# A change to a kernel

A Trainium2 kernel in raw Bass. Each change is traced through the code before it is run; then its result is given, and at the end why.

## The inputs

From the reference program:

~~~python
D_MODEL = 1024
BATCH = 1
SEQ = 1024
DEPTH = 1
MLA_HEADS = 8
MLA_Q_LORA = 256
MLA_KV_LORA = 128
MLA_NOPE_DIM = 64
MLA_ROPE_DIM = 32
MLA_V_DIM = 64
ROPE_THETA = 10000.0
Q_BLOCK = 128
SC_DIM = 256
SC_WIDTH = 3
SSD_HEADS = 4
SSD_HEAD_DIM = 64
SSD_GROUPS = 2
SSD_STATE = 128
SSD_CONV_WIDTH = 4
SSD_CHUNK = 128
FFN_DIM = 2816
FFN_CONV_WIDTH = 3
NORM_EPS = 1e-6
MLA_QK_DIM = MLA_NOPE_DIM + MLA_ROPE_DIM
MLA_OUT = MLA_HEADS * MLA_V_DIM
SSD_DIM = SSD_HEADS * SSD_HEAD_DIM
SSD_CONV_DIM = SSD_DIM + 2 * SSD_GROUPS * SSD_STATE
SSD_IN = SSD_DIM + SSD_CONV_DIM + SSD_HEADS
IN_WIDTHS = (MLA_Q_LORA, MLA_KV_LORA, MLA_ROPE_DIM, SC_DIM, SC_DIM, SC_DIM, SSD_IN)
IN_SPLITS = tuple(int(v) for v in np.cumsum(IN_WIDTHS)[:-1])
D_IN = sum(IN_WIDTHS)
D_MIX = MLA_OUT + SC_DIM + SSD_DIM
N_HEADS_A = 4
HEAD_DIM_A = 64
W_A = N_HEADS_A * 2 * HEAD_DIM_A
N_HEADS_B = 4
HEAD_DIM_B = D_MODEL // 8
W_B = N_HEADS_B * HEAD_DIM_B
CONV_W = 4
MLSTM_CHUNK = 64
EPS = 1e-6
def setup_inputs(seed=0):
    out = dict(first_inputs(seed))
    for name, value in second_inputs(seed + 1).items():
        if name != "x":
            out[name + "_2"] = value
    return out
def setup_inputs(seed=0):
    import zlib
    import numpy as np
    out = dict(_drawn_inputs(seed))
    spreads = {}
    factors = {'norm_ffn_pre': 2.82,
     'norm_ffn_post': 11.037,
     'mla_q_norm': 8.0,
     'mla_kv_norm': 8.0,
     'ssd_conv_b': 7.781,
     'ssd_dt_bias': 22.368,
     'ssd_norm': 30.112,
     'norm_a_2': 111.666,
     'norm_b_2': 96.828,
     'ssd_a_log': 8.0,
     'ffn_conv_b': 4.972,
     'norm_post_2': 13.955}
    for name, (base, spread) in spreads.items():
        noise = np.random.default_rng([zlib.crc32(name.encode()), seed]).standard_normal(out[name].shape)
        drawn = base * np.exp(spread * noise) if base else spread * noise
        out[name] = __import__('jax').numpy.asarray(drawn.astype(out[name].dtype))
    for name, factor in factors.items():
        out[name] = (out[name] * factor).astype(out[name].dtype)
    return out
~~~

## The kernel

This version passes the check below. Parts that the changes do not touch are left out, as marked.

~~~python
from contextlib import ExitStack, contextmanager
import numpy as np
import concourse.bass as bass
from concourse import mybir
ALU = mybir.AluOpType
ACT = mybir.ActivationFunctionType
AX = mybir.AxisListType
F32 = mybir.dt.float32
F32R = mybir.dt.float32r
BF16 = mybir.dt.bfloat16
I32 = mybir.dt.int32
P = 128
S = 1024
D = 1024
KT = D // P
TT = S // P
HALF = 512
# ... lines 18 to 29 left out
STAGE_GROUPS = [("x", TT), ("in", 18), ("krot", 1), ("cols", 1), ("ssd", 2 * 11), ("mla", 11 * MLA_HEADS),
                ("out", KT), ("ffn_first", 4), ("ffn", 12 * (FFN_PAIRS - 1)), ("ffn_last", 8),
                ("diff", 22 * DIFF_HEADS), ("gates", 2), ("mlstm", 17 * ML_HEADS),
                ("merge", 4 * KT), ("out2", KT), ("y", TT)]
def starts(stages):
    at, out = 0, {}
    for name, n in stages:
        out[name] = at
        at += n
# ... lines 39 to 46 stand in the diff
          ("merged", 8)]
SPLIT0, _ = starts(SPLITS)
VECTORS = [("norm_mix_pre", 8), ("norm_mix_post", 8), ("norm_ffn_pre", 8), ("norm_ffn_post", 8),
           ("norm_pre_2", 8), ("norm_post_2", 8), ("mla_q_norm", 2), ("mla_kv_norm", 1),
# ... lines 51 to 56 left out
def program(nc, wts, x_in, pos, vec_in, sq_in, aug_in, lam_in, y_out):
    spill = nc.dram_tensor("x_spill", (P, KT * S), F32).ap()
    with ExitStack() as ctx:
# ... lines 60 to 64 left out
        def sem(name):
            return ctx.enter_context(nc.semaphore(name))
        X = at("X", 0, [P, KT, S])
        RAW = at("RAW", 32, [P, KT, S])
        HH = at("HH", 64, [P, KT, S], F32R)
        HL = at("HL", 96, [P, KT, S], F32R)
        WR = at("WR", 128, [P, 2, KT * P])
        WH = at("WH", 136, [P, 2, KT * P], F32R)
        WL = at("WL", 144, [P, 2, KT * P], F32R)
        SQ = at("SQ", 152, [P, 2, S])
        RS = at("RS", 160, [P, S])
        T = at("T", 164, [P, 2, S])
# ... lines 77 to 148 left out
        OUT2 = at("OUT2", 172, [P, KT, S])
# ... lines 150 to 152 left out
        PO = ctx.enter_context(nc.psum_tensor("PO", [P, 2, HALF], F32))
        POf = PO[:, :, :].rearrange("p a n -> p (a n)")
# ... lines 155 to 158 left out
        w_used = sem("w_used")
        zero_set = sem("zero_set")
        g_ready = sem("g_ready")
# ... lines 162 to 165 left out
        x_loaded = [sem(f"x_loaded{i}") for i in range(TT)]
        consts_ready = sem("consts_ready")
# ... lines 168 to 173 stand in the diff
        xbc_ready = sem("xbc_ready")
        rows_act, rows_dve = sem("rows_act"), sem("rows_dve")
# ... lines 176 to 183 left out
        m_neg, m_exp, m_prob = sem("m_neg"), sem("m_exp"), sem("m_prob")
        t_ready = sem("t_ready")
        t_free = sem("t_free")
        pv_half, att_free = sem("pv_half"), sem("att_free")
        out_act, out_dve = sem("out_act"), sem("out_dve")
# ... lines 189 to 195 stand in the diff
        d_neg, d_exp, d_prob, d_tready, d_tfree, d_half = (sem(n) for n in (
            "d_neg", "d_exp", "d_prob", "d_tready", "d_tfree", "d_half"))
        d_o, d_sq, d_root, d_y = (sem(n) for n in ("d_o", "d_sq", "d_root", "d_y"))
# ... lines 199 to 203 left out
        m_mn, m_me, m_dd, m_e, m_pp, m_used, m_acc, m_abs, m_h, m_sq, m_root, m_y = (
            sem(n) for n in ("m_mn", "m_me", "m_dd", "m_e", "m_pp", "m_used", "m_acc", "m_abs",
                             "m_h", "m_sq", "m_root", "m_y"))
        g_sig, g_prod, g_done = sem("g_sig"), sem("g_prod"), sem("g_done")
        o2_act, o2_dve, x_back = sem("o2_act"), sem("o2_dve"), sem("x_back")
        y_act, y_dve = sem("y_act"), sem("y_dve")
# ... lines 210 to 216 stand in the diff
            return vec[:, VEC0[name] + k:VEC0[name] + k + 1]
        class Groups:
            def __init__(self, stage, i=0, stride=0, first=0):
                self.base, self.i, self.stride = GROUP0[stage] + first, i, stride
                assert stride % 2 == 0
            def slot(self, k):
                return (self.base + k) % 2
            def psum(self, k):
                return PG[:, self.slot(k), :]
            def before(self, pe, k):
                n = (self.base + k) // 2
                if n or not isinstance(self.i, int):
                    pe.wait_ge(g_free[self.slot(k)], self.i * (self.stride // 2) + n)
            def ready(self, eng, k):
                eng.wait_ge(g_ready, self.i * self.stride + (self.base + k + 1))
            def free(self, k):
                return g_free[self.slot(k)]
            def wait_free(self, eng, k):
                eng.wait_ge(g_free[self.slot(k)],
                            self.i * (self.stride // 2) + ((self.base + k) // 2 + 1))
        class Steps:
# ... lines 238 to 244 left out
            def loop(self, start, end, per):
                n0 = self.n
                with self.eng.Fori(start, end) as i:
                    self.off = i * per - start * per
                    yield i
                assert self.n - n0 == per, (self.n - n0, per)
# ... lines 251 to 261 stand in the diff
                for c in range(comps):
                    q, k = operands(c)
                    n = k0 + comps * t + c
                    g.before(pe, n)
                    for h in range(t // 4 + 1):
                        end = min((h + 1) * HALF, (t + 1) * P)
                        pe.matmul(g.psum(n)[:, h * HALF:end], q[:, t * P:(t + 1) * P],
                                  k[:, h * HALF:end], start=True, stop=end != (t + 1) * P)
                    pe.matmul(g.psum(n)[:, t * P:(t + 1) * P], identb[:, :], aheadb[:, :],
                              start=False, stop=True).then_inc(g_ready, 1)
# ... lines 272 to 335 left out
        def _(pool):
            pool.memset(zero[:, :], 0.0).then_inc(zero_set, 1)
            pool.wait_ge(zero_set, 1)
            def split(i, s, reused):
                pool.wait_ge(w_loaded[s], 16 * i + 16)
                if reused:
                    pool.wait_ge(w_used, 2 * i + s)
                pool.tensor_tensor(WH[:, s, :], WR[:, s, :], zero[:, :].to_broadcast([P, KT * P]),
                                   ALU.add).then_inc(w_hi, 1)
# ... lines 345 to 354 left out
        def _(pe):
            for semaphore in PRIMED["pe"]:
                pe.sem_inc(semaphore, 1)
            def product(out, blocks, first=None):
                for h in range(2):
                    cut = slice(h * HALF, (h + 1) * HALF)
                    for n, (slot, b, hi, lo) in enumerate(blocks):
# ... lines 362 to 367 left out
                        m = pe.matmul(out[:, cut], WL[:, slot, w], hi[:, cut], start=False, stop=last)
                return m
            def unit(stage, k, i=0, stride=0):
                pe.wait_ge(w_split, i * stride + (UNIT0[stage] + k + 1))
                return unit_slot(stage, k)
            def projection(stage, g, k, u, hi, lo, i=0, stride=0):
                slot = unit(stage, u, i, stride)
# ... lines 375 to 380 stand in the diff
                    pe.wait_ge(n_sq, t0 + k + 1)
                    for h in range(2):
                        m = pe.matmul(PO[:, h, :], ones, SQ[:, k % 2, h * HALF:(h + 1) * HALF],
                                      start=k == 0, stop=k == tiles - 1)
                        if h == 1:
                            m.then_inc(n_sq_used, 1)
            def wait_split(name):
                pe.wait_ge(s_lo, SPLIT0[name] + dict(SPLITS)[name])
            def turn(out, src, g=None, k=None):
                for t in range(TT):
                    m = pe.transpose(out[:, t * P:(t + 1) * P], src[:, t * P:(t + 1) * P], ident)
# ... lines 392 to 394 left out
            for t in range(TT):
                pe.wait_ge(x_loaded[t], 16)
# ... lines 397 to 404 stand in the diff
            g = Groups("krot")
            pe.wait_ge(krot_t, 1)
            g.before(pe, 0)
            for h in range(2):
                m = pe.matmul(g.psum(0)[:, h * HALF:(h + 1) * HALF], rope_sum,
                              RAW[:, 3, h * HALF:(h + 1) * HALF], start=True, stop=True)
            m.then_inc(g_ready, 1)
# ... lines 412 to 414 left out
            turn(g.psum(0), DR[:, :]).then_inc(g_ready, 1)
            pe.wait_ge(xbc_ready, 6)
            for grp in range(2):
                g = Groups("ssd", first=11 * grp)
                g.before(pe, 0)
                turn(g.psum(0), XBC[:, grp, :]).then_inc(g_ready, 1)
                for hh in range(2):
# ... lines 422 to 426 left out
                    m.then_inc(g_ready, 1)
                def scores(j):
# ... lines 429 to 434 left out
                    m.then_inc(g_ready, 1)
# ... lines 436 to 459 left out
            with pe.Fori(0, MLA_HEADS // 2) as i:
                g = Groups("mla", i, 22)
                for hh in range(2):
                    slot = unit("mla", hh, i, 2)
# ... lines 464 to 467 left out
                    product(g.psum(2 * hh + 1), [(slot, 2, KNH[:, 0, :], KNL[:, 0, :])])\
                        .then_inc(g_ready, 1)
                for hh in range(2):
                    pe.wait_ge(kv_cp, 2 * i + (hh + 1))
                    g.before(pe, 4 + hh)
                    turn(g.psum(4 + hh), KV[:, hh, :]).then_inc(g_ready, 1)
                def scores(t, hh):
# ... lines 475 to 480 left out
                    pe.matmul(g.psum(n)[:, t * P:(t + 1) * P], identb[:, :], aheadb[:, :],
                              start=False, stop=True).then_inc(g_ready, 1)
# ... lines 483 to 505 left out
                for t in range(TT):
# ... lines 507 to 509 left out
                            scores(t + 1, hh)
                    if t == 3 or t == 7:
# ... lines 512 to 525 stand in the diff
                    projection("ffn", g, k + n, u + n, HH, HL, i, stride)
            def down(g, k, u, pair, i=0, stride=0):
                pe.wait_ge(f_lo, 2 * pair + 2)
                for m in range(DOWN):
                    if m % 4 == 0:
                        slot = unit("ffn", u + m // 4, i, stride)
                    g.before(pe, k + m)
                    last = product(g.psum(k + m), [(slot, 2 * (m % 4) + b, GH[:, b, :], GL[:, b, :])
# ... lines 534 to 540 stand in the diff
                gate_up(g, 0, 4, i, 6)
                down(g, 2, 6, i, i, 6)
                gate_up(g, 10, 8, i, 6)
            g = Groups("ffn_last")
            down(g, 0, 4 + 6 * (FFN_PAIRS - 1), FFN_PAIRS - 1)
            norm("ffn_post")
            norm("pre2")
            wait_split("pre2")
            pe.wait_ge(aug_set, 1)
            with pe.Fori(0, DIFF_HEADS) as i:
# ... lines 551 to 555 left out
                turn(g.psum(4), DVT[:, :]).then_inc(g_ready, 1)
# ... lines 557 to 567 left out
                m.then_inc(g_ready, 1)
# ... lines 569 to 572 left out
            turn(g.psum(1), GR[:, :]).then_inc(g_ready, 1)
            with pe.Fori(0, ML_HEADS // 2) as i:
                g = Groups("mlstm", i, 34)
                for hh in range(2):
# ... lines 577 to 581 left out
                    turn(g.psum(o + 5), MVT[:, :]).then_inc(g_ready, 1)
                    pe.wait_ge(m_sel, head + 1)
                    for n in range(2):
# ... lines 585 to 589 left out
                        m.then_inc(g_ready, 1)
                    pe.wait_ge(m_q, 2 * head + 2)
                    pe.wait_ge(m_vop, head + 1)
                    def scores(j):
# ... lines 594 to 599 left out
                        m.then_inc(g_ready, 1)
# ... lines 601 to 616 left out
                    g.before(pe, o + 16)
                    for h in range(2):
# ... lines 619 to 645 stand in the diff
                m.then_inc(g_ready, 1)
        @block.scalar
        def _(act):
# ... lines 649 to 663 stand in the diff
                    act.wait_ge(s_raw, t0 + k + 1)
                    raw = RAW[:, k, :] if name in ("mix", "y", "merged") else T[:, (t0 + k) % 2, :]
                    act.activation(hi[:, k, :], raw, ACT.Copy).then_inc(s_hi, 1)
            act.wait_ge(consts_ready, 1)
            g = Groups("x")
            for t in range(0, TT, 2):
                g.ready(act, t)
                act.activation(X[:, :, t * P:(t + 1) * P], g.psum(t).rearrange("p (k n) -> p k n", k=KT),
                               ACT.Copy).then_inc(g.free(t), 1)
# ... lines 673 to 678 left out
            for k in range(4):
                g.ready(act, k)
                act.activation(RAW[:, k, :], g.psum(k), ACT.Copy).then_inc(g.free(k), 1)
            for j in range(2):
# ... lines 683 to 686 left out
                else:
                    act.wait_ge(s_lo, 8)
                act.activation(T[:, 0, :], g.psum(k), ACT.Copy).then_inc(g.free(k), 1)
# ... lines 690 to 695 left out
            for j in range(6):
                k = 12 + j
                g.ready(act, k)
                act.activation(XBC[:, j, :], g.psum(k), ACT.Identity, bias=v("ssd_conv", 5 * j + 4),
                               scale=v("ssd_conv", 5 * j + 3)).then_inc(in_act, 1)
                g.wait_free(act, k)
                act.activation(XBC[:, j, :], XBC[:, j, :], ACT.Silu).then_inc(xbc_ready, 1)
            def log1p_rows(base, rows, n_dve):
                act.wait_ge(rows_dve, n_dve + 1)
                act.activation(rows[:, 1, :], rows[:, 1, :], ACT.Exp, scale=-1.0).then_inc(rows_act, 1)
# ... lines 706 to 717 left out
                g = Groups("ssd", first=11 * grp)
# ... lines 719 to 739 left out
            with act.Fori(0, MLA_HEADS // 2) as i:
                g = Groups("mla", i, 22)
                for hh in range(2):
                    g.ready(act, 2 * hh + 1)
                    act.activation(KV[:, hh, :], g.psum(2 * hh + 1), ACT.Copy).then_inc(kv_cp, 1)
# ... lines 745 to 747 left out
                    act.sem_inc(g.free(2 * hh + 1), 1)
                def exp(t, hh):
# ... lines 750 to 754 left out
                    act.sem_inc(g.free(6 + 2 * t + hh), 1)
                def evacuate_pair(t, hh):
                    for q in range(t // 4 + 1):
# ... lines 758 to 762 left out
                        act.activation(PTB[:, hh, 4 * q:4 * q + m, (t % 4) * P:(t % 4 + 1) * P],
                                       PT[:, n % 2, 0:m * P].rearrange("p (b n) -> p b n", b=m),
                                       ACT.Copy).then_inc(t_free, 1)
# ... lines 766 to 771 left out
                        exp(t + 1, 0)
                        exp(t + 1, 1)
# ... lines 774 to 789 stand in the diff
                if isinstance(j, int):
                    return vec[:, c + 16 * j:c + 16 * j + 1]
                return vec[:, bass.ds(16 * j + c, 1)]
            def tile(g, k, pair, x):
                tile_no = 2 * pair + x
                for part, buf in ((0, VG), (1, VU)):
# ... lines 796 to 798 left out
                    act.activation(buf[:, :], g.psum(k + part), ACT.Identity,
                                   bias=ffn_vec(part, 3, pair, x),
                                   scale=ffn_vec(part, 2, pair, x)).then_inc(f_act, 1)
# ... lines 802 to 804 left out
            def hi(pair, x, downs):
# ... lines 806 to 809 left out
                act.activation(GH[:, x, :], PRD[:, :], ACT.Copy).then_inc(f_hi, 1)
            g = Groups("ffn_first")
            tile(g, 0, 0, 0)
            hi(0, 0, None)
            tile(g, 2, 0, 1)
            hi(0, 1, None)
            with act.Fori(1, FFN_PAIRS) as i:
                g = Groups("ffn", i, 12, first=-12)
                tile(g, 0, i, 0)
# ... lines 819 to 829 stand in the diff
            act.wait_ge(lam_prod, 1)
            act.activation(cols[:, 8:10], cols[:, 8:10], ACT.Exp).then_inc(lam_exp, 1)
            act.wait_ge(spilled, 16)
            act.wait_ge(aug_k, 1)
            for rows, c in ((slice(64, 66), 0), (slice(0, 2), 1)):
# ... lines 835 to 837 left out
            with act.Fori(0, DIFF_HEADS) as i:
# ... lines 839 to 841 left out
                act.activation(DK[64:128, 1, :], g.psum(1)[64:128, :], ACT.Copy).then_inc(d_k, 1)
                act.wait_ge(d_k, i + 1)
                act.sem_inc(g.free(1), 1)
                g.ready(act, 2)
                act.activation(DVT[:, :], g.psum(2), ACT.Copy).then_inc(d_v, 1)
                act.wait_ge(d_v, i + 1)
                act.sem_inc(g.free(2), 1)
# ... lines 849 to 851 left out
                def exp(t):
                    act.wait_ge(d_neg, i * TT + (t + 1))
                    for c in range(2):
                        act.activation(DP[:, t % 2, c, 0:(t + 1) * P],
                                       g.psum(5 + 2 * t + c)[:, 0:(t + 1) * P], ACT.Exp,
                                       bias=cols[:, 4 + 2 * (t % 2) + c:5 + 2 * (t % 2) + c],
                                       scale=0.125,
# ... lines 859 to 861 left out
                        act.sem_inc(g.free(5 + 2 * t + c), 1)
                evacuate(act, exp, DPT, i, d_tready, d_tfree, d_half)
                primed(act, d_half, 2 * i + 2)
                act.activation(SQ[:, 0, :], POf, ACT.Square).then_inc(d_sq, 1)
                act.wait_ge(d_sq, i + 1)
                act.activation(DO[:, :], POf, ACT.Copy).then_inc(d_o, 1)
# ... lines 868 to 877 left out
            act.activation(GROWS[:, 0, :], g.psum(0)[32:36, :], ACT.Identity,
                           bias=vec[32:36, gb:gb + 1]).then_inc(g.free(0), 1)
            log1p_rows(1, GROWS, 2)
            with act.Fori(0, ML_HEADS // 2) as i:
                g = Groups("mlstm", i, 34)
                for hh in range(2):
                    o, head = 17 * hh, 2 * i + hh
                    primed(act, m_y, head)
                    for n, buf in ((0, MQ), (1, MK)):
                        g.ready(act, o + n)
                        c = VEC0["ml_conv"] + 4 * n + 8 * hh + 3
                        act.activation(MC[:, :], g.psum(o + n), ACT.Copy,
                                       scale=vec[:, bass.ds(16 * i + c, 1)]).then_inc(m_conv, 1)
# ... lines 891 to 894 left out
                    act.activation(MVT[:, :], g.psum(o + 2), ACT.Copy).then_inc(m_v, 1)
                    act.wait_ge(m_v, head + 1)
                    act.sem_inc(g.free(o + 2), 1)
# ... lines 898 to 902 left out
                    act.activation(MN[:, :], g.psum(o + 6), ACT.Copy).then_inc(m_mn, 1)
                    act.wait_ge(m_mn, head + 1)
                    act.sem_inc(g.free(o + 6), 1)
# ... lines 906 to 908 left out
                    act.sem_inc(g.free(o + 7), 1)
# ... lines 910 to 916 left out
                    act.activation(SQ[:, 0, :], MH[:, :], ACT.Square).then_inc(m_sq, 1)
                    g.ready(act, o + 16)
                    act.activation(RS[:, :], g.psum(o + 16), ACT.Sqrt, bias=v("eps"),
                                   scale=1.0 / P).then_inc(m_root, 1)
                    act.wait_ge(m_root, head + 1)
                    act.sem_inc(g.free(o + 16), 1)
            split("y", YH)
            with act.Fori(0, KT // 2) as i:
                g = Groups("merge", i, 8)
                for n in range(2):
                    tile_no = 2 * i + n
                    primed(act, g_done, tile_no)
                    g.ready(act, 4 * n)
                    act.activation(MS[:, :], g.psum(4 * n), ACT.Sigmoid).then_inc(g.free(4 * n), 1)
                    g.ready(act, 4 * n + 1)
# ... lines 932 to 951 stand in the diff
                    act.activation(OUTB[:, t % 4, :], g.psum(t), ACT.Copy).then_inc(g.free(t), 1)
                g.wait_free(act, t)
# ... lines 954 to 957 left out
        def _(dve):
            for semaphore in PRIMED["dve"]:
                dve.sem_inc(semaphore, 1)
            step = Steps(dve, dve_step)
            def reciprocal_root(name):
                dve.wait_ge(n_root, NORM_INDEX[name] + 1)
# ... lines 964 to 968 left out
            def split(name, make, lo):
                t0, n = SPLIT0[name], dict(SPLITS)[name]
                def low(k):
                    dve.wait_ge(s_hi, t0 + k + 1)
                    raw = RAW[:, k, :] if make is None else T[:, (t0 + k) % 2, :]
                    dve.tensor_tensor(lo[:, k, :], raw, HI[name][:, k, :].bitcast(F32),
                                      ALU.subtract).then_inc(s_lo, 1)
                if make is None:
                    for k in range(n):
                        dve.sem_inc(s_raw, 1)
# ... lines 979 to 981 left out
                for k in range(n):
                    if t0 + k >= 2:
                        dve.wait_ge(s_lo, t0 + k - 1)
                    make(k, T[:, (t0 + k) % 2, :]).then_inc(s_raw, 1)
                    if k:
                        low(k - 1)
# ... lines 988 to 1004 stand in the diff
                                                   ALU.mult, ALU.add)
                    if d < len(weights):
# ... lines 1007 to 1022 left out
            for j in range(2):
# ... lines 1024 to 1030 left out
                for d in (1, 2):
                    if d == 2:
                        dve.wait_ge(in_dve, 3 * j + 1)
                    dve.scalar_tensor_tensor(SQ[:, 0, d:], T[:, 1, 0:S - d], v("sc_conv", 3 * j + 2 - d),
                                             SQ[:, 0, d:], ALU.mult, ALU.add).then_inc(in_dve, 1)
# ... lines 1036 to 1040 left out
                dve.sem_inc(in_dve, 1)
# ... lines 1042 to 1104 left out
                g = Groups("ssd", first=11 * grp)
# ... lines 1106 to 1123 left out
                        prev = Groups("ssd", first=11 * ((c - 1) // 2))
# ... lines 1125 to 1161 left out
            for k in range(2):
                dve.scalar_tensor_tensor(RAW[:, 6 + k, :], YS[:, k, :], v("ssd_norm", k), RS[:, :],
                                         ALU.mult, ALU.mult).then_inc(n_done, 1)
            dve.wait_ge(n_done, NDONE["ssd"])
# ... lines 1166 to 1169 left out
            dve.sem_inc(krot_done, 1)
            with step.loop(0, MLA_HEADS // 2, 2 * (TT + TT)) as i:
                g = Groups("mla", i, 22)
                for hh in range(2):
# ... lines 1174 to 1177 left out
                    dve.sem_inc(g.free(2 * hh), 1)
                for hh in range(2):
# ... lines 1180 to 1184 left out
                    dve.sem_inc(g.free(4 + hh), 1)
# ... lines 1186 to 1191 left out
                def normalise(t, hh):
# ... lines 1193 to 1195 left out
                    dve.tensor_scalar(PR[:, hh, 0:n], PR[:, hh, 0:n], cols[:, 6 + hh:7 + hh], None,
                                      ALU.mult).then_inc(m_prob, 1)
                for t in range(TT):
                    maximum(t, 0)
                    maximum(t, 1)
                    normalise(t, 0)
# ... lines 1202 to 1214 stand in the diff
            def ffn_vec(part, tap, j, x):
                c = VEC0["ffn_conv"] + 8 * x + 4 * part + tap
                if isinstance(j, int):
                    return vec[:, c + 16 * j:c + 16 * j + 1]
                return vec[:, bass.ds(16 * j + c, 1)]
# ... lines 1220 to 1230 left out
            def low(pair, x):
                tile_no = 2 * pair + x
# ... lines 1233 to 1243 stand in the diff
            tile(g, 2, 0, 1)
            low(0, 1)
            with step.loop(1, FFN_PAIRS, 4) as i:
                g = Groups("ffn", i, 12, first=-12)
                tile(g, 0, i, 0)
                accumulate(g, 2)
                g.wait_free(dve, 8)
                g.wait_free(dve, 9)
                low(i, 0)
# ... lines 1253 to 1262 stand in the diff
            lam4 = lam_sb[:, :].rearrange("p (a b n) -> p a b n", a=2, b=2)
            step(dve.tensor_tensor(lam4[:, :, 0, :], lam4[:, :, 0, :], lam4[:, :, 1, :], ALU.mult))
            dve.reduce_sum(cols[:, 8:10], lam4[:, :, 0, :], AX.X).then_inc(lam_prod, 1)
            dve.wait_ge(lam_exp, 1)
            step(dve.tensor_tensor(cols[:, 8:9], cols[:, 8:9], cols[:, 9:10], ALU.subtract))
            dve.tensor_scalar(cols[:, 14:15], cols[:, 8:9], LAM_INIT, -1.0, ALU.add, ALU.mult)\
# ... lines 1269 to 1273 left out
            dve.sem_inc(aug_k, 1)
            dve.wait_ge(aug_loaded, 64)
            dve.sem_inc(aug_set, 1)
            with step.loop(0, DIFF_HEADS, 3 + 2 * TT + 3 * TT + 2) as i:
# ... lines 1278 to 1284 left out
                dve.sem_inc(g.free(0), 1)
# ... lines 1286 to 1289 left out
                dve.sem_inc(g.free(4), 1)
# ... lines 1291 to 1345 left out
            with step.loop(0, ML_HEADS // 2, 2 * (4 + 1 + TT + 5)) as i:
                g = Groups("mlstm", i, 34)
                for hh in range(2):
# ... lines 1349 to 1376 left out
                    for j in range(TT):
# ... lines 1378 to 1382 left out
                        dve.tensor_scalar(MD[:, j % 2, j * P:], MN[:, j * P:], acol, 0.0,
                                          ALU.add, ALU.min).then_inc(m_dd, 1)
# ... lines 1385 to 1401 left out
                    dve.tensor_tensor(RAW[:, bass.ds(2 * i + (4 + hh), 1), :], MH[:, :], MZ[:, :],
                                      ALU.mult).then_inc(m_y, 1)
            primed(dve, m_y, ML_HEADS)
            split("y", None, YL)
            with step.loop(0, KT // 2, 2) as i:
                g = Groups("merge", i, 8)
                for n in range(2):
# ... lines 1409 to 1417 left out
                    dve.sem_inc(g.free(4 * n + 3), 1)
                    dve.tensor_tensor(RAW[:, bass.ds(2 * i + n, 1), :], MA[:, :], MS2[:, :], ALU.add)\
# ... lines 1420 to 1436 stand in the diff
                dve.tensor_copy(OUTB[:, t % 4, :], g.psum(t)).then_inc(g.free(t), 1)
_VECTORS_P = ("norm_mix_pre", "norm_mix_post", "norm_ffn_pre", "norm_ffn_post", "norm_pre_2",
              "norm_post_2", "mla_q_norm", "mla_kv_norm", "ssd_norm")
def _blocks(w, columns):
    out = np.zeros((len(columns), P, KT, P), w.dtype)
    for u, c in enumerate(columns):
# ... lines 1443 to 1445 left out
def _weights(a):
# ... lines 1447 to 1453 left out
    parts = _blocks(w_in, [o if o is not None else [] for o in order])
# ... lines 1455 to 1471 left out
    def gate_up(pair):
        return _blocks(up, [tile(part * FFN + (2 * pair + x) * P) for x in range(2) for part in range(2)])
# ... lines 1474 to 1547 left out
def kernel(**inputs):
# ... lines 1549 to 1562 left out
    args = [nc.dram_tensor(k, x.shape, mybir.dt.from_np(x.dtype), kind="ExternalInput").ap()
            for k, x in arrays.items()]
    args.append(nc.dram_tensor("y", (S, D), F32, kind="ExternalOutput").ap())
# ... lines 1566 to 1568 left out
~~~

## The check

Each version is built for the chip and then run in the instruction-level simulator with its race detector on. The run must end, and the outputs must be finite and agree with the reference within bounds. A version can fail by a data race, a semaphore race, a deadlock, NaN or inf, wrong values, a read of memory that it has not written, or a refusal by the build. The simulator fills memory that was never written with NaN and refuses most reads of bytes that still belong to an earlier tile.

## Change 1, to the kernel above

~~~diff
--- before.py
+++ after.py
@@ -39,8 +39,9 @@
     return out, at
 UNIT0, UNITS = starts(STAGE_UNITS)
 GROUP0, GROUPS = starts(STAGE_GROUPS)
-NORMS = [("mix_pre", 8), ("ssd", 2), ("q", 2), ("kv", 1), ("mix_post", 8), ("ffn_pre", 8),
-         ("ffn_post", 8), ("pre2", 8), ("post2", 8)]
+NORMS = [("mix_pre", 8), ("ssd", 2), ("q", 2), ("kv", 1), ("mix_post", 1), ("ffn_pre", 8),
+         ("ffn_post", 1), ("pre2", 8), ("post2", 1)]
+POST_NORMS = ["mix_post", "ffn_post", "post2"]
 NORM_TILES0, _ = starts(NORMS)
 NORM_INDEX = {name: i for i, (name, _) in enumerate(NORMS)}
 SPLITS = [("mix_pre", 8), ("q", 2), ("kv", 1), ("mix", 8), ("ffn_pre", 8), ("pre2", 8), ("y", 8),
@@ -168,6 +169,7 @@
         x_act, x_dve = sem("x_act"), sem("x_dve")
         n_sq, n_sq_used = sem("n_sq"), sem("n_sq_used")
         n_sum, n_root = sem("n_sum"), sem("n_root")
+        sq_new, sq_sum = sem("sq_new"), sem("sq_sum")
         s_raw, s_hi, s_lo = sem("s_raw"), sem("s_hi"), sem("s_lo")
         n_done = sem("n_done")
         in_act, in_dve = sem("in_act"), sem("in_dve")
@@ -189,7 +191,6 @@
         acc_zero = sem("acc_zero")
         f_act, f_silu, f_prod, f_hi, f_lo, f_down = (sem(n) for n in (
             "f_act", "f_silu", "f_prod", "f_hi", "f_lo", "f_down"))
-        ffn_done = sem("ffn_done")
         spilled, aug_set, aug_k, lam_loaded, lam_prod, lam_exp, lam_ready = (sem(n) for n in (
             "spilled", "aug_set", "aug_k", "lam_loaded", "lam_prod", "lam_exp", "lam_ready"))
         d_q, d_k, d_v, d_z, d_vop = (sem(n) for n in ("d_q", "d_k", "d_v", "d_z", "d_vop"))
@@ -210,7 +211,7 @@
         y_stored = [sem(f"y_stored{i}") for i in range(4)]
         PRIMED = {"pe": [pv_half, d_half, m_used],
                   "act": [att_free, d_o],
-                  "dve": [m_y, d_y, m_pp, g_done, d_prob, m_prob]}
+                  "dve": [sq_sum, m_y, d_y, m_pp, g_done, d_prob, m_prob]}
         def primed(eng, semaphore, value):
             eng.wait_ge(semaphore, value + 1)
         def v(name, k=0):
@@ -251,11 +252,8 @@
                 self.off, self.n = 0, n0 + per * (end - start)
         def unit_slot(stage, k):
             return (UNIT0[stage] + k) % 2
-        NDONE, total = {}, 0
-        for name, tiles in NORMS:
-            if name in ("ssd", "mix_post", "ffn_post", "post2"):
-                total += tiles
-                NDONE[name] = total
+        NDONE0 = {"ssd": 0, "mix_post": 2, "ffn_post": 2 + KT, "post2": 2 + 2 * KT}
+        NDONE = {"ssd": 2, "mix_post": 2 + KT, "ffn_post": 2 + 2 * KT, "post2": 2 + 4 * KT}
         def attention(pe, g, k0, comps, operands, probs, ptb, vals, head, sems, opens, closes, acc):
             prob_ready, tr_ready, tr_free, half_done = sems
             def scores(t):
@@ -375,6 +373,28 @@
                 g.before(pe, k)
                 product(g.psum(k), [(slot, b, hi[:, b, :], lo[:, b, :]) for b in range(KT)],
                         w_used).then_inc(g_ready, 1)
+            def first_pair(stage, g, k, name, hi=HH, lo=HL):
+                slots = []
+                for n in range(2):
+                    slots.append(unit(stage, n))
+                    g.before(pe, k + n)
+                for b in range(KT):
+                    pe.wait_ge(s_lo, SPLIT0[name] + b + 1)
+                    w = slice(b * P, (b + 1) * P)
+                    for n, slot in enumerate(slots):
+                        for h in range(2):
+                            cut = slice(h * HALF, (h + 1) * HALF)
+                            out = g.psum(k + n)[:, cut]
+                            m = pe.matmul(out, WH[:, slot, w], hi[:, b, cut], start=b == 0, stop=False)
+                            if b == 0 and n == 0 and h == 0:
+                                m.then_inc(w_used, 1)
+                            m = pe.matmul(out, WH[:, slot, w], lo[:, b, cut], start=False, stop=False)
+                            if b == KT - 1 and n == 1 and h == 1:
+                                m.then_inc(w_used, 1)
+                            m = pe.matmul(out, WL[:, slot, w], hi[:, b, cut], start=False,
+                                          stop=b == KT - 1)
+                        if b == KT - 1:
+                            m.then_inc(g_ready, 1)
             def norm(name):
                 tiles, t0, n = dict(NORMS)[name], NORM_TILES0[name], NORM_INDEX[name]
                 for k in range(tiles):
@@ -397,8 +417,8 @@
                 g.before(pe, t)
                 turn(g.psum(t), RAW[:, t, :]).then_inc(g_ready, 1)
             norm("mix_pre")
-            wait_split("mix_pre")
-            with pe.Fori(0, 9) as i:
+            first_pair("in", Groups("in"), 0, "mix_pre")
+            with pe.Fori(1, 9) as i:
                 g = Groups("in", i, 2)
                 for k in range(2):
                     projection("in", g, k, k, HH, HL, i, 2)
@@ -512,14 +532,13 @@
                         for hh in range(2):
                             pe.wait_ge(v_op, 2 * i + (hh + 1))
                             values(t // 4, hh)
-            wait_split("mix")
-            with pe.Fori(0, KT // 2) as i:
+            first_pair("out", Groups("out"), 0, "mix")
+            with pe.Fori(1, KT // 2) as i:
                 g = Groups("out", i, 2)
                 for k in range(2):
                     projection("out", g, k, k, HH, HL, i, 2)
             norm("mix_post")
             norm("ffn_pre")
-            wait_split("ffn_pre")
             DOWN = 8
             def gate_up(g, k, u, i=0, stride=0):
                 for n in range(2):
@@ -534,7 +553,7 @@
                                                    for b in range(2)], w_used if m % 4 == 0 else None)
                     last.then_inc(g_ready, 1)
             g = Groups("ffn_first")
-            gate_up(g, 0, 0)
+            first_pair("ffn", g, 0, "ffn_pre")
             gate_up(g, 2, 2)
             with pe.Fori(0, FFN_PAIRS - 1) as i:
                 g = Groups("ffn", i, 12)
@@ -619,27 +638,27 @@
                         m = pe.matmul(g.psum(o + 16)[:, h * HALF:(h + 1) * HALF], ones,
                                       SQ[:, 0, h * HALF:(h + 1) * HALF], start=True, stop=True)
                     m.then_inc(g_ready, 1)
-            wait_split("y")
             with pe.Fori(0, KT // 2) as i:
                 g = Groups("merge", i, 8)
                 for n in range(2):
                     for k in range(2):
                         projection("merge", g, 4 * n + k, 3 * n + k, HH, HL, i, 6)
                     slot = unit("merge", 3 * n + 2, i, 6)
+                    wait_split("y")
                     for k in range(2):
                         g.before(pe, 4 * n + 2 + k)
                         product(g.psum(4 * n + 2 + k),
                                 [(slot, 4 * k + b, YH[:, 4 * k + b, :], YL[:, 4 * k + b, :])
                                  for b in range(4)], w_used if k == 0 else None).then_inc(g_ready, 1)
-            wait_split("merged")
-            with pe.Fori(0, KT // 2) as i:
+            first_pair("out2", Groups("out2"), 0, "merged")
+            with pe.Fori(1, KT // 2) as i:
                 g = Groups("out2", i, 2)
                 for k in range(2):
                     projection("out2", g, k, k, HH, HL, i, 2)
             norm("post2")
-            pe.wait_ge(n_done, NDONE["post2"])
             g = Groups("y")
             for t in range(TT):
+                pe.wait_ge(n_done, NDONE["post2"] - (KT if t < TT // 2 else 0))
                 g.before(pe, t)
                 for k in range(KT):
                     m = pe.transpose(g.psum(t)[:, k * P:(k + 1) * P], X[:, k, t * P:(t + 1) * P], ident)
@@ -649,15 +668,32 @@
             for semaphore in PRIMED["act"]:
                 act.sem_inc(semaphore, 1)
             step = Steps(act, act_step)
-            def norm(name, src, width):
+            def square(src, k):
+                act.activation(T[:, k % 2, :], src, ACT.Square).then_inc(sq_new, 1)
+            def root(name, width):
+                act.wait_ge(n_sq_used, NORM_TILES0[name] + dict(NORMS)[name])
+                act.activation(RS[:, :], POf, ACT.Sqrt, bias=v("eps"), scale=1.0 / width)\
+                   .then_inc(n_root, 1)
+            def norm(name, src, width, after=None):
                 tiles, t0, n = dict(NORMS)[name], NORM_TILES0[name], NORM_INDEX[name]
                 for k in range(tiles):
+                    if after is not None:
+                        act.wait_ge(n_done, NDONE0[after] + k + 1)
                     if t0 + k >= 2:
                         act.wait_ge(n_sq_used, t0 + k - 1)
                     act.activation(SQ[:, k % 2, :], src(k), ACT.Square).then_inc(n_sq, 1)
-                act.wait_ge(n_sq_used, t0 + tiles)
-                act.activation(RS[:, :], POf, ACT.Sqrt, bias=v("eps"), scale=1.0 / width)\
-                   .then_inc(n_root, 1)
+                root(name, width)
+            def out_tiles(stage, post, dst):
+                with act.Fori(0, KT // 2) as i:
+                    g = Groups(stage, i, 2)
+                    for k in range(2):
+                        g.ready(act, k)
+                        primed(act, sq_sum, 2 * i + KT * POST_NORMS.index(post))
+                        act.activation(dst[:, bass.ds(2 * i + k, 1), :], g.psum(k), ACT.Copy)
+                        m = act.activation(T[:, k, :], g.psum(k), ACT.Square)
+                        m.then_inc(sq_new, 1)
+                        act.wait_ge(sq_new, 2 * i + (KT * POST_NORMS.index(post) + k + 1))
+                        act.sem_inc(g.free(k), 1)
             def split(name, hi):
                 t0 = SPLIT0[name]
                 for k in range(dict(SPLITS)[name]):
@@ -774,16 +810,9 @@
                 primed(act, pv_half, 4 * i + 4)
                 act.activation(RAW[:, bass.ds(i, 1), :], POf, ACT.Copy).then_inc(att_free, 1)
             split("mix", HH)
-            with act.Fori(0, KT // 2) as i:
-                g = Groups("out", i, 2)
-                g.ready(act, 0)
-                act.activation(RAW[:, bass.ds(2 * i, 1), :], g.psum(0), ACT.Copy).then_inc(g.free(0), 1)
-            g = Groups("out")
-            g.wait_free(act, 6)
-            g.wait_free(act, 7)
-            norm("mix_post", lambda k: RAW[:, k, :], D)
-            act.wait_ge(n_done, NDONE["mix_post"])
-            norm("ffn_pre", lambda k: X[:, k, :], D)
+            out_tiles("out", "mix_post", RAW)
+            root("mix_post", D)
+            norm("ffn_pre", lambda k: X[:, k, :], D, "mix_post")
             split("ffn_pre", HH)
             def ffn_vec(part, tap, j, x):
                 c = VEC0["ffn_conv"] + 8 * x + 4 * part + tap
@@ -819,11 +848,14 @@
                 hi(i, 0, lambda: g.ready(act, 9))
                 tile(g, 10, i, 1)
                 hi(i, 1, None)
-            act.wait_ge(ffn_done, 1)
+            g = Groups("ffn_last")
+            for k in range(KT):
+                g.wait_free(act, k)
+                primed(act, sq_sum, KT + max(k - 1, 0))
+                square(RAW[:, k, :], k)
             act.dma_start(lam_sb[:, :], lam_in.to_broadcast([P, 4 * 64])).then_inc(lam_loaded, 16)
-            norm("ffn_post", lambda k: RAW[:, k, :], D)
-            act.wait_ge(n_done, NDONE["ffn_post"])
-            norm("pre2", lambda k: X[:, k, :], D)
+            root("ffn_post", D)
+            norm("pre2", lambda k: X[:, k, :], D, "ffn_post")
             act.dma_start(spill, X[:, :, :].rearrange("p k n -> p (k n)")).then_inc(spilled, 16)
             split("pre2", HH)
             act.wait_ge(lam_loaded, 16)
@@ -932,20 +964,14 @@
                     act.activation(MS2[:, :], g.psum(4 * n + 1), ACT.Sigmoid)\
                        .then_inc(g.free(4 * n + 1), 1)
             split("merged", HH)
-            with act.Fori(0, KT // 2) as i:
-                g = Groups("out2", i, 2)
-                g.ready(act, 0)
-                act.activation(OUT2[:, bass.ds(2 * i, 1), :], g.psum(0), ACT.Copy).then_inc(g.free(0), 1)
+            out_tiles("out2", "post2", OUT2)
             act.wait_ge(spilled, 16)
             act.wait_ge(g_ready, GROUP0["out2"])
             act.dma_start(X[:, :, :].rearrange("p k n -> p (k n)"), spill).then_inc(x_back, 16)
-            g = Groups("out2")
-            g.wait_free(act, 6)
-            g.wait_free(act, 7)
-            norm("post2", lambda k: OUT2[:, k, :], D)
+            root("post2", D)
             g = Groups("y")
             for t in range(TT):
-                if t % 2 == 0:
+                if t % 2 == 0 or t < TT // 2:
                     g.ready(act, t)
                     if t >= 4:
                         act.wait_ge(y_stored[t % 4], 16)
@@ -988,17 +1014,34 @@
                 low(n - 1)
             HI = {"mix_pre": HH, "q": QNH, "kv": KNH, "mix": HH, "ffn_pre": HH, "pre2": HH,
                   "y": YH, "merged": HH}
-            def norm_residual(name, vname, src):
+            def norm_residual(name, vname, src, parts=1):
                 reciprocal_root(name)
-                done = NDONE[name] - KT
-                for k in range(KT):
-                    if k >= 2:
-                        dve.wait_ge(n_done, done + k - 1)
-                    step(dve.scalar_tensor_tensor(T[:, k % 2, :], src(k), v(vname, k), RS[:, :],
-                                                  ALU.mult, ALU.mult))
-                    dve.tensor_tensor(X[:, k, :], X[:, k, :], T[:, k % 2, :], ALU.add)\
-                       .then_inc(n_done, 1)
+                for n in range(parts):
+                    cut = slice(n * S // parts, (n + 1) * S // parts)
+                    for k in range(KT):
+                        done = NDONE0[name] + n * KT + k
+                        if n * KT + k >= 2:
+                            dve.wait_ge(n_done, done - 1)
+                        step(dve.scalar_tensor_tensor(T[:, k % 2, cut], src(k)[:, cut], v(vname, k),
+                                                      RS[:, cut], ALU.mult, ALU.mult))
+                        dve.tensor_tensor(X[:, k, cut], X[:, k, cut], T[:, k % 2, cut], ALU.add)\
+                           .then_inc(n_done, 1)
                 dve.wait_ge(n_done, NDONE[name])
+            def zero_sum():
+                step(dve.memset(SQ[:, 0, :], 0.0))
+            def add_square(n, k):
+                dve.wait_ge(sq_new, n + 1)
+                primed(dve, sq_sum, n)
+                dve.tensor_tensor(SQ[:, 0, :], SQ[:, 0, :], T[:, k, :], ALU.add).then_inc(sq_sum, 1)
+            def end_sum(post):
+                primed(dve, sq_sum, KT * (POST_NORMS.index(post) + 1))
+                dve.sem_inc(n_sq, 1)
+            def sum_squares(post):
+                zero_sum()
+                with dve.Fori(0, KT // 2) as i:
+                    for k in range(2):
+                        add_square(2 * i + (KT * POST_NORMS.index(post) + k), k)
+                end_sum(post)
             def taps(g, k, out, weights, then):
                 for d, w in enumerate(weights, 1):
                     ins = dve.scalar_tensor_tensor(out[:, d:], g.psum(k)[:, 0:S - d], w, out[:, d:],
@@ -1202,13 +1245,7 @@
                     normalise(t, 1)
             primed(dve, att_free, MLA_HEADS // 2)
             split("mix", None, HL)
-            with dve.Fori(0, KT // 2) as i:
-                g = Groups("out", i, 2)
-                g.ready(dve, 1)
-                dve.tensor_copy(RAW[:, bass.ds(2 * i + 1, 1), :], g.psum(1)).then_inc(g.free(1), 1)
-            g = Groups("out")
-            g.wait_free(dve, 6)
-            g.wait_free(dve, 7)
+            sum_squares("mix_post")
             norm_residual("mix_post", "norm_mix_post", lambda k: RAW[:, k, :])
             step(dve.memset(RAW[:, :, :].rearrange("p k n -> p (k n)"), 0.0))
             norm_split("ffn_pre", "norm_ffn_pre", lambda k: X[:, k, :], HL)
@@ -1233,11 +1270,12 @@
                 dve.wait_ge(f_hi, tile_no + 1)
                 dve.tensor_tensor(GL[:, x, :], PRD[:, :], GH[:, x, :].bitcast(F32),
                                   ALU.subtract).then_inc(f_lo, 1)
-            def accumulate(g, k):
+            def accumulate(g, k, after=lambda m: None):
                 for m in range(KT):
                     g.ready(dve, k + m)
                     dve.tensor_tensor(RAW[:, m, :], RAW[:, m, :], g.psum(k + m), ALU.add)\
                        .then_inc(g.free(k + m), 1)
+                    after(m)
             g = Groups("ffn_first")
             tile(g, 0, 0, 0)
             low(0, 0)
@@ -1253,10 +1291,12 @@
                 tile(g, 10, i, 1)
                 low(i, 1)
             g = Groups("ffn_last")
-            accumulate(g, 0)
+            zero_sum()
+            accumulate(g, 0, lambda m: add_square(KT + m - 1, (m - 1) % 2) if m else None)
+            add_square(2 * KT - 1, 1)
+            end_sum("ffn_post")
             g.wait_free(dve, 6)
             g.wait_free(dve, 7)
-            dve.sem_inc(ffn_done, 1)
             norm_residual("ffn_post", "norm_ffn_post", lambda k: RAW[:, k, :])
             norm_split("pre2", "norm_pre_2", lambda k: X[:, k, :], HL)
             dve.wait_ge(lam_loaded, 16)
@@ -1420,17 +1460,11 @@
                        .then_inc(g_done, 1)
             primed(dve, g_done, KT)
             split("merged", None, HL)
-            with dve.Fori(0, KT // 2) as i:
-                g = Groups("out2", i, 2)
-                g.ready(dve, 1)
-                dve.tensor_copy(OUT2[:, bass.ds(2 * i + 1, 1), :], g.psum(1)).then_inc(g.free(1), 1)
-            g = Groups("out2")
-            g.wait_free(dve, 6)
-            g.wait_free(dve, 7)
+            sum_squares("post2")
             dve.wait_ge(x_back, 16)
-            norm_residual("post2", "norm_post_2", lambda k: OUT2[:, k, :])
+            norm_residual("post2", "norm_post_2", lambda k: OUT2[:, k, :], 2)
             g = Groups("y")
-            for t in range(1, TT, 2):
+            for t in range(TT // 2 + 1, TT, 2):
                 g.ready(dve, t)
                 if t >= 4:
                     dve.wait_ge(y_stored[t % 4], 16)
~~~

### Trace

1. The hunks in order.
   - `NORMS`: mix_post, ffn_post and post2 drop from 8 tiles to 1. `POST_NORMS` is new.
   - Semaphores: `sq_new` and `sq_sum` added, `ffn_done` removed. `sq_sum` joins `PRIMED["dve"]`.
   - `NDONE0`/`NDONE` become literals; post2 gets 16 steps.
   - PE `first_pair`: two units interleaved over blocks; touches `WH`, `WL`, both `PG` slots, `s_lo`, `w_used`, `g_ready`.
   - PE "in", "out", ffn_first and "out2" call `first_pair`, and the loops start at 1. `wait_split("y")` moves inside the merge loop. The y transposes of tiles 0 to 3 wait on half of post2's `n_done` steps.
   - ACT: `square`, `root`, `norm(after)` and `out_tiles`; `T`, `RAW`/`OUT2`, `sq_new`, `g_free`.
   - ACT ffn_last: squares of `RAW` into `T`. The y evacuations move to ACT for the first half.
   - DVE: `norm_residual` in parts; `zero_sum`, `add_square`, `end_sum`, `sum_squares` on `SQ[:, 0, :]`, `T`, `sq_sum`, `n_sq`; `accumulate(after)`.

2. Norm counts. `NORM_TILES0` becomes mix_pre 0, ssd 8, q 10, kv 12, mix_post 13, ffn_pre 14, ffn_post 22, pre2 23, post2 31. At mix_post PE waits `n_sq` >= 14. ACT supplied 13 and `end_sum` supplies the 14th. `root` waits `n_sq_used` >= 14 before ACT raises `n_sq` to 15, so the two incrementing engines are ordered. At ffn_pre, k=0 rewrites `SQ[:, 0, :]`, which the mix_post matmul read; that same `root` wait closes it. At k=2 the wait is `n_sq_used` >= 15, the reader of k=0.

3. `T` and `sq_sum` in `out_tiles`. Tile 2i writes `T[:, 0, :]` after `sq_sum` >= 2i+1, that is 2i sums finished beyond the primed 1; its former reader is sum 2i-2. Tile 2i+1 needs sum 2i-1, which is within the first 2i sums. First trip: value 1, met by priming. Last trip, i=3: 7, so six sums; sums 4 and 5 are covered. `add_square(n)` waits `sq_new` >= n+1 and then `sq_sum` >= n+1, so each read of `SQ` follows the previous sum's completion. `end_sum` for mix_post waits 9, all eight sums.

4. The copy in `out_tiles` has no increment: `act.activation(dst[...], g.psum(k), ACT.Copy)`. Is the slot released while the copy still reads? The release follows `act.wait_ge(sq_new, ...)` on the later Square. The Trainium skill states that the ScalarE queue is strict FIFO and that an engine-attached increment fires on completion, so the Square's completion stands behind the copy. `dst` is `RAW`, which `split("mix")` reads; tile 0 is ready only after `first_pair` has waited for every `s_lo` of mix, so those reads are over.

5. `first_pair` accumulation. Unit 0 goes to `g.psum(k)`, unit 1 to `g.psum(k + 1)`. Each slot is 1024 fp32, two 2 KiB banks, so the four open halves lie in four banks, and each has `start=b == 0` once. No group clears another's bits.

6. `first_pair` and the weight buffers. What does one `w_used` count mean? In `down` the argument is `w_used if m % 4 == 0 else None` while one slot serves four values of m; in merge it is `w_used if k == 0 else None` while the slot serves both k. The parameter is called `first`. So it is counted once per unit, while the unit is in its first product. The exact matmul is in lines left out, but any place inside that product gives the same result below.

7. The consumer is the Pool: `split(i, s, reused)` handles unit u = 2i+s, since it waits `w_loaded[s]` for `16 * i + 16`. Then `pool.wait_ge(w_used, 2 * i + s)`, so `w_used` >= u before `WH[:, s, :]` is rewritten. With one count per unit, u counts exist only once units 0 to u-1 have all started. That is the condition under which unit u-2, the former owner of the slot, is finished. It also means unit u is not split until PE has begun unit u-1.

8. What does `first_pair` do before its first matmul?
   `slots.append(unit(stage, n))` runs for n=0 and n=1, and `unit` does `pe.wait_ge(w_split, ... UNIT0[stage] + k + 1)`. With U = `UNIT0[stage]`, PE waits for U+1 and then U+2 split units. Only afterwards comes the matmul with `m.then_inc(w_used, 1)` under `b == 0 and n == 0 and h == 0`.

9. The call for "in": U=0, units 0 and 1. With two slots these are the first uses, the case the flag `reused` excuses; otherwise unit 1 would wait for `w_used` >= 1. The calls of `split` are left out, but the passing code is compatible with either reading. With first uses excused, "in" goes through. Unit 2 then waits for 2: the second increment is on unit 1's last `WH`-times-lo matmul, issued after all of unit 0, and the Trainium skill has matmuls completing in program order. Slot 0 is free then.

10. The call for "out": U is past the 18 "in" products and the mla units, so both slots have been used.
    - When PE reaches `first_pair("out", ...)`, units 0 to U-1 have started and `w_used` = U.
    - Pool splits unit U: it needs U, which is met, and `w_split` can reach U+1. PE's first wait passes.
    - Pool comes to unit U+1: it needs `w_used` >= U+1, and the count is U.
    - PE waits `w_split` >= U+2, which needs unit U+1 split. Its only increment to U+1 sits on the first matmul, after this wait.
    
    Each waits for the other.

11. Can another increment break the cycle? `w_used` is not in `PRIMED["pe"]`. A surplus of one from an earlier stage would have let Pool rewrite a slot in use in the passing code, whose wait of exactly u carries no spare. Nor can Pool skip ahead: `w_split` counts units in order. The old loop did `projection(..., k, k, ...)`, which waited for unit U alone, ran it with its count, then waited for U+1; the cycle is new with `first_pair`.

12. Remaining places. ffn_first and "out2" call the same routine with reused slots and would stop the same way. `sq_sum` in ffn_last: square k waits for 8 + max(k-1, 0) sums; for k >= 2, `T[:, k % 2, :]` was last read by sum 8+k-2, number 7+k, so the wait for 7+k sums is exact. `accumulate` adds square m-1 only after accumulating tile m, and square m-1 needs just tile m-1 freed and sums that come before its own, so no cycle there. For y, tiles 0 to 3 wait `n_done` >= 2+3*8 = 26, the first eight half-width sums of post2 after 18; columns 0 to 511 are then final. Whether `SQ` or `T` shares bytes with the FFN buffers is in lines left out.

13. Weighing. The norm counts, `T` rotation and half-width output hold together on the printed lines. The weight handshake does not: `first_pair` demands two split units before it counts the first as started, while Pool will not split the second until that count arrives. This holds on every schedule at "out", before any later stage. The residual doubt is the unseen body of `product` and the unseen `split` calls. Forecast: the run stops for ever with PE on `w_split` and Pool on `w_used`.

Verdict before the run: it deadlocks (chance of passing: 6 in 100).

### Result

The version deadlocked.

~~~text
DeadlockException: Deadlock detected!
simulate(): machine quiescent with 6 timeline(s) still parked — deadlock:
  Core 0: PL waits for PE, PE waits for PL.
  The program has branches, so an instruction said to be still to come may never run.
  Core 0: PL is stuck at I-206 (TensorTensor, kernel.py:341): w_used (Sem104) is 26 and must be >= 27. PE I-1134 (Matmult, kernel.py:388) would add 1, but comes 1 instruction after I-1133, where PE is stuck; 40 more instructions would add to it.
  Core 0: PE is stuck at I-1133 (EventSemaphore, just before kernel.py:388): w_split (Sem103) is 27 and must be >= 28. PL I-203 (TensorTensor, kernel.py:344) adds 1 on each pass of its loop, and PL is stuck in that loop at I-206; 2 more instructions would add to it.
  Core 0: SP is stuck at I-7843 (FusedRegOps, just before kernel.py:324): w_split (Sem103) is 27 and must be >= 28. PL I-203 (TensorTensor, kernel.py:344) adds 1 on each pass of its loop, and PL is stuck in that loop at I-206; 2 more instructions would add to it.
  Core 0: ACT is stuck at I-4440 (RegisterAlu, just before kernel.py:692): g_ready (Sem106) is 138 and must be >= 139. PE I-1230 (Matmult, kernel.py:394) would add 1, but comes 90 instructions after I-1133, where PE is stuck; 105 more instructions would add to it.
  Core 0: DVE is stuck at I-6175 (EventSemaphore, just before kernel.py:1035): sq_new (Sem127) is 0 and must be >= 1. ACT I-4449 (Activation, kernel.py:693) would add 1, but comes 3 instructions after I-4440, where ACT is stuck; 11 more instructions would add to it.
~~~

## Trying a fix

Step 10 found this fault: U is 26 at "out"; the Pool's `w_used` 26/27 and PE's `w_split` 27/28 are its two waits. The repair runs unit U's counted matmul before PE waits for unit U+1; one change in `first_pair` serves all four calls.

~~~diff
--- before.py
+++ after.py
@@ -375,12 +375,12 @@
                         w_used).then_inc(g_ready, 1)
             def first_pair(stage, g, k, name, hi=HH, lo=HL):
-                slots = []
-                for n in range(2):
-                    slots.append(unit(stage, n))
-                    g.before(pe, k + n)
+                slots = [unit_slot(stage, n) for n in range(2)]
                 for b in range(KT):
                     pe.wait_ge(s_lo, SPLIT0[name] + b + 1)
                     w = slice(b * P, (b + 1) * P)
                     for n, slot in enumerate(slots):
+                        if b == 0:
+                            unit(stage, n)
+                            g.before(pe, k + n)
                         for h in range(2):
                             cut = slice(h * HALF, (h + 1) * HALF)
~~~

Unit U's first matmul now raises `w_used` to U+1 before PE waits for unit U+1, so the Pool can split it. The second count still follows every matmul of unit U, which protects its slot from unit U+2. No count changes. The remaining risk is a fault behind the stop: the uncounted copy in `out_tiles`, or a buffer shared with `SQ` or `T` in left-out lines. The handshake itself closes, so a pass is likely. Chance of passing: 77 in 100.

The patched version passed the check.

The run confirms that the patched routine gets through every `first_pair` call, with reused slots at "out", ffn_first and "out2"; the patched version was not run on a chip. It cures the fault: the Pool's `w_used` condition stays, and PE still waits for each unit before its first use. No part of the change is given up, since the two units still interleave over the blocks. The risks the forecast named behind the stop did not show in the simulator.

## Why change 1 failed

The deciding rule is in the Pool's code: under `if reused:` it asks for `w_used` >= u before it splits unit u, so a wait for that unit may not stand before the count of unit u-1. In the passing kernel `projection` kept to this: it waited for one unit, began and counted it, and only then came to the next.

A chip would hang too (not run): the wait is unsatisfiable by program order, a cause of kernel hangs that the Trainium skill's page "Debugging Trainium Hangs" names.

The trace in hindsight. The forecast was right, by the right cause, and step 10 decided it. The result settles step 9's doubt: "in" got through, so its first two units did not need a count. It also agrees with step 6's reading of one count per unit, which rested in part on left-out lines of `product`. Step 12 named ffn_first and "out2" as further stops; the failing run never reached them, and the patched version makes the same calls with the repaired routine. Step 12 left open whether `SQ` or `T` shares bytes with the FFN buffers; the patched version keeps those accesses and met no race in the simulator.

To carry over. When a loop that takes weight units one by one is changed to hold two at once, check that no wait for the second unit stands before the increment, made by the first, that lets the producer prepare it; test a call whose slots are being reused, as well as the first use.
